# A change to a kernel

A Trainium2 kernel in Tile for eight cores. Each change is traced through the code before it is run; then its result is given, and at the end why.

## The inputs

From the reference program:

~~~python
D_MODEL = 2048
BATCH = 1
SEQ = 512
DEPTH = 1
S5_WIDTH = D_MODEL // 4
S5_GROUP = 16
S5_GROUPS = S5_WIDTH // S5_GROUP
S5_STATE = 64
S5_DT_MIN = 1e-3
S5_DT_MAX = 1e-1
POOL_WIDTH = D_MODEL // 4
POOL_WINDOWS = (2, 4, 8, 16)
POOL_NGROUPS = len(POOL_WINDOWS)
POOL_GROUP = POOL_WIDTH // POOL_NGROUPS
GLA_HEADS = 4
GLA_V_WIDTH = D_MODEL // 2
GLA_K_WIDTH = GLA_V_WIDTH // 2
GLA_DK = GLA_K_WIDTH // GLA_HEADS
GLA_DV = GLA_V_WIDTH // GLA_HEADS
GLA_GATE_RANK = 16
GLA_TAU = 16.0
GLA_CHUNK = 64
MIX_WIDTH = S5_WIDTH + POOL_WIDTH + GLA_V_WIDTH
IN_SPLITS = (S5_WIDTH, POOL_WIDTH, GLA_K_WIDTH, GLA_K_WIDTH, GLA_V_WIDTH, GLA_GATE_RANK, GLA_V_WIDTH)
IN_WIDTH = sum(IN_SPLITS)
D_FF = 5632
CONV_WIDTH = 3
PLE_DIM = 256
EPS = 1e-6
kernel_name = "hymba_s5_pool_gla_hybrid"
~~~

The reference program's inputs, by name, type and shape, before any split over the cores:

~~~text
x: bfloat16 [1, 512, 2048]
p: bfloat16 [1, 1, 512, 256]
norm_mix_w: bfloat16 [1, 2048]
w_in: bfloat16 [1, 2048, 4112]
s5_a_re: bfloat16 [1, 32, 64]
s5_a_im: bfloat16 [1, 32, 64]
s5_log_dt: bfloat16 [1, 32]
s5_b_re: bfloat16 [1, 32, 64, 16]
s5_b_im: bfloat16 [1, 32, 64, 16]
s5_c_re: bfloat16 [1, 32, 16, 64]
s5_c_im: bfloat16 [1, 32, 16, 64]
s5_d: bfloat16 [1, 512]
s5_w_glu: bfloat16 [1, 512, 512]
s5_b_glu: bfloat16 [1, 512]
pool_w: bfloat16 [1, 4, 128, 128]
pool_scale: bfloat16 [1, 512]
gla_w_a2: bfloat16 [1, 16, 512]
gla_b_a: bfloat16 [1, 512]
gla_norm_w: bfloat16 [1, 256]
w_out: bfloat16 [1, 2048, 2048]
norm_ffn_w: bfloat16 [1, 2048]
w_up: bfloat16 [1, 2048, 11264]
conv_w: bfloat16 [1, 3, 5632]
conv_b: bfloat16 [1, 5632]
w_down: bfloat16 [1, 5632, 2048]
norm_ple_w: bfloat16 [1, 2048]
w_ple: bfloat16 [1, 256, 2048]
w_pg: bfloat16 [1, 2048, 2048]
final_norm_w: bfloat16 [2048]
~~~

## The kernel

This version passes the check below. Parts that the changes do not touch are left out, as marked.

~~~python
import math
import ml_dtypes
import numpy as np
import concourse.bass as bass
from concourse import mybir
ALL = ("core_a", "core_b", "hbm")
HEAD = ("core_a", "core_b")
GROUPS = [list(range(8))]
BF = mybir.dt.bfloat16
F32 = mybir.dt.float32
I32 = mybir.dt.int32
U16 = mybir.dt.uint16
AF = mybir.ActivationFunctionType
ALU = mybir.AluOpType
AX = mybir.AxisListType
EPS = 1e-6
D = 2048
FF = 704
def input_shard_spec():
    return {
        "s5_a_re": (None, ALL, None),
        "s5_a_im": (None, ALL, None),
# ... lines 23 to 43 left out
def _bf(a):
    return np.ascontiguousarray(a, dtype=np.float32).astype(ml_dtypes.bfloat16)
def _constants():
# ... lines 47 to 66 left out
    mult = np.concatenate([np.arange(7, -1, -1), np.arange(1, 9), [0.5], 8.0 * np.arange(1, 65)]).astype(np.float32)
    sg = np.where(np.arange(128) < 64, 1.0, -1.0).astype(np.float32)[:, None]
    one = np.ones((128, 1), np.float32)
    c["cf"] = np.concatenate([np.tile(mult, (128, 1)), sg, -0.5 * one, math.pi / 2 * one], axis=1)
# ... lines 71 to 80 left out
NM = 81
def kernel(tc, ins, outs):
    nc = tc.nc
    V, A, P, T = nc.vector, nc.scalar, nc.gpsimd, nc.tensor
# ... lines 85 to 92 left out
    S = nc.sync
    LE, TS = "natural_log_exp_and_others", "silu_and_others"
# ... lines 95 to 98 left out
    ):
        def acc(name, shape=(128, 512), dt=F32):
            return pp.tile(list(shape), dt, name=name, tag="acc", bufs=5)
        def mix(name, shape=(128, 512), dt=F32):
            return pp.tile(list(shape), dt, name=name, tag="mix", bufs=3)
        def tmp(name, shape, dt=F32, bufs=1, tag=None):
            return sp.tile(list(shape), dt, name=name, tag=tag or name, bufs=bufs)
        def mm(out, lhsT, rhs, start, stop, **kw):
            return T.matmul(out, lhsT, rhs, start=start, stop=stop, **kw)
        def allgather(out, in_, n=None):
            with tc.collective(replica_groups=GROUPS, shared_outs=[out], sems=1) as cc:
                (recv,) = cc.sems
                inc = cc.remote_dma_broadcast_einops(out, in_, remote_sem=recv, repeat="R p f -> S p R f")
                cc.wait_inc(recv, inc, acquire=[out])
        ENG = mybir.EngineType
        with tc.manual_schedule(engines={ENG.PE, ENG.DVE, ENG.Activation, ENG.SP}):
            xin = ins["x"][0]
            xtt = [wp.tile([128, 2, D], BF, name=f"xt{h}", tag=f"M{h}") for h in range(2)]
            xt = [xtt[i // 2][:, i % 2, :] for i in range(4)]
            win = wp.tile([128, 16, 656], BF, name="win", tag="R1")
            wsrc = ins["w_in"][0].rearrange("(k p) n -> p k n", p=128)
            head = pid // 2
            def load_win(dst, off, n, pieces):
                st = 16 // pieces
                for i in range(pieces):
                    ks = slice(st * i, st * i + st)
                    s_ = wsrc[:, ks, bass.ds(off, n)] if not isinstance(off, int) else wsrc[:, ks, off:off + n]
                    S.dma_start(out=win[:, ks, dst:dst + n], in_=s_)
# ... lines 127 to 129 left out
            vrc = wp.tile([4, 128], BF, name="vrc")
            V.memset(vrc[:], 0.0)
            wa2 = wp.tile([16, 128], BF, name="wa2")
            ce = wp.tile([64, 960], BF, name="ce")
            cr = tmp("crep", [64, 512], BF, tag="mmsg", bufs=2)
            cst = wp.tile([128, 896], BF, name="cst")
# ... lines 136 to 155 left out
            vra = wp.tile([64, 128], BF, name="vra")
            vrb = wp.tile([64, 128], BF, name="vrb")
            V.memset(vra[:], 0.0)
            V.memset(vrb[:], 0.0)
            ca = wp.tile([128, 256], BF, name="ca")
            cf = wp.tile([128, 84], F32, name="cf")
# ... lines 162 to 167 left out
            ldt = wp.tile([128, 4], BF, name="ldt")
            X0 = wp.tile([128, 4, 16], BF, name="X0")
            Y0 = wp.tile([128, 4, 16], BF, name="Y0")
            craw = wp.tile([64, 2, 128], BF, name="craw")
# ... lines 172 to 184 left out
            poolc = wp.tile([128, 20], F32, name="poolc")
            P.dma_start(out=poolc[:], in_=dram_pool[bass.ds(pidp, 1), :, :].rearrange("o p f -> (o p) f"))
            wglu = wp.tile([64, 8, 64], BF, name="wglu")
            P.dma_start(out=wglu[:], in_=ins["s5_w_glu"][0].rearrange("(r p) c -> p r c", p=64))
            def row(r, n, src):
                S.dma_start(out=vrb[r:r + n, 0:src.shape[-1]], in_=src)
# ... lines 191 to 198 left out
            def wload(out, in_):
                ins = S.dma_start(out=out, in_=in_).ins
                if len(queue) >= 2:
                    tc.add_manual_dep(ins, queue[-2].name, mybir.DependencyInfo(mybir.DependencyClass.Sync, mybir.DependencyReason.DATA), reason="load depth")
                queue.append(ins)
            plw = wp.tile([128, 4, 128], BF, name="plw")
            wload(out=plw[:], in_=ins["pool_w"][0].rearrange("g c d -> c g d"))
            wo = wp.tile([128, 8, 2, 256], BF, name="wo", tag="WO")
            wosrc = ins["w_out"][0]
            wopool = wp.tile([128, 4, 256], BF, name="wopool", tag="wopool")
# ... lines 209 to 212 left out
            xcol = wp.tile([128, 4, 256], BF, name="xcol")
            wload(out=xcol[:], in_=xin[:, bass.ds(pid * 256, 256)].rearrange("(t p) c -> p t c", p=128))
            fnw = wp.tile([128, 256], BF, name="fnw")
            wload(out=fnw[:], in_=ins["final_norm_w"][:].partition_broadcast(128))
            wup = wp.tile([128, 22528], BF, name="wup")
# ... lines 218 to 232 left out
            ptok = wp.tile([128, 4, 256], BF, name="ptok", tag="ptok")
            wload(out=ptok[:], in_=ins["p"][0, 0].rearrange("(t p) c -> p t c", p=128))
            wple = wp.tile([128, 2, 256], BF, name="wple")
            wload(out=wple[:], in_=ins["w_ple"][0].rearrange("(k p) c -> p k c", p=128))
            def rsqrt_pool(out, ss, n, inv):
                v = tmp("rq_v", [128, 4])
                V.tensor_scalar(v[:, 0:n], ss, inv, EPS, ALU.mult, ALU.add)
                P.tensor_tensor(out, v[:, 0:n], neghalf.to_broadcast([128, n]), ALU.pow)
            def rsqrt_dve(out, ss, n, inv):
                v = tmp("rn_v", [128, 8])
                V.tensor_scalar(v[:, 0:n], ss, inv, EPS, ALU.mult, ALU.add)
                i = tmp("rn_i", [128, 8], I32)
                V.tensor_scalar(i[:, 0:n], v[:, 0:n].bitcast(I32), 1, -1, ALU.arith_shift_right, ALU.bitwise_xor)
                V.tensor_scalar_add_int(i[:, 0:n], i[:, 0:n], 0x5F3759E0)
                y = i[:, 0:n].bitcast(F32)
                for it in range(2):
                    a = tmp("rn_a", [128, 8], bufs=2)
                    V.scalar_tensor_tensor(a[:, 0:n], y, -0.5, y, ALU.mult, ALU.mult)
                    V.tensor_tensor(a[:, 0:n], a[:, 0:n], v[:, 0:n], ALU.mult)
                    if it < 1:
                        y2 = tmp("rn_y", [128, 8], bufs=2)
                        o = y2[:, 0:n]
                    else:
                        o = out
                    V.scalar_tensor_tensor(o, a[:, 0:n], 1.5, y, ALU.add, ALU.mult)
                    y = o
            ones_f = wp.tile([128, 128], F32, name="ones_f")
            V.memset(ones_f[:], 1.0)
            ones_b = wp.tile([128, 1], BF, name="ones_b")
            V.memset(ones_b[:], 1.0)
            resett = wp.tile([128, 256], F32, name="resett")
# ... lines 264 to 266 left out
            identft = wp.tile([128, 128], F32, name="identft")
            V.tensor_copy(identft[:], ident)
            identf = identft[:]
            def bcast_mm(name, rs):
                ps = mix(name + "_ps")
                for t in range(2):
                    dg = tmp("bc_dg", [128, 128], bufs=2)
                    V.tensor_scalar(dg[:], identf, rs[:, t:t + 1], None, ALU.mult)
                    mm(ps[:, 128 * t:128 * t + 128], ones_f[:], dg[:], True, True)
                return ps
            def bcast_ev(name, ps):
                out = tmp(name, [128, 256], tag={"rshb1": "g_m"}.get(name))
                (V.tensor_copy if name == "rsxb0" else A.copy)(out[:], ps[:, 0:256])
                return out
            def bcast_tokens(name, rs):
                return bcast_ev(name, bcast_mm(name, rs))
            def run(*gens):
                live = list(gens)
                while live:
                    for g in list(live):
                        if next(g, "end") == "end":
                            live.remove(g)
            xTT = wp.tile([128, 20, 512], BF, name="xTT", tag="WD")
            xT = [xTT[:, 0:16, 256 * h:256 * h + 256] for h in range(2)]
            xsq = xTT[:, 16:20, :].rearrange("p a b -> p (a b)")
            rsx = [wp.tile([128, 2], F32, name=f"rsx{h}") for h in range(2)]
            ssx = [wp.tile([128, 2], F32, name=f"ssx{h}") for h in range(2)]
            rsxb = {}
            xtp = {}
            def head_of(g, n):
                for _ in range(n):
                    next(g)
                    yield
            def square(h, t):
                A.activation(xsq, xt[2 * h + t], AF.Square, accum_out=ssx[h][:, t:t + 1])
            def xtrans(h, kgs, ts_):
                for kg in kgs:
                    if (h, kg) not in xtp:
                        xtp[h, kg] = acc(f"xtp{h}_{kg}", [128, 4, 256], BF)
                    for k in range(4):
                        kk = 4 * kg + k
                        for t in ts_:
                            T.transpose(xtp[h, kg][:, k, 128 * t:128 * t + 128], xt[2 * h + t][:, 128 * kk:128 * kk + 128], ident)
            def xevac_v(h, kg, c):
                n = c.stop - c.start
                V.tensor_tensor(xT[h][:, 4 * kg:4 * kg + 4, c], xtp[h, kg][:, :, c], vA[:, 4 * kg:4 * kg + 4].unsqueeze(2).to_broadcast([128, 4, n]), ALU.mult)
            def xevac_p(h, kg):
                P.tensor_tensor(xT[h][:, 4 * kg:4 * kg + 4, :], xtp[h, kg][:], vA[:, 4 * kg:4 * kg + 4].unsqueeze(2).to_broadcast([128, 4, 256]), ALU.mult)
            def xevac_a(h, kg, ks=range(4)):
                for k in ks:
                    A.activation(xT[h][:, 4 * kg + k, :], xtp[h, kg][:, k, :], AF.Copy, scale=vA[:, 4 * kg + k:4 * kg + k + 1])
            vA = wp.tile([128, 64], F32, name="vA")
            vB = wp.tile([128, 64], F32, name="vB")
            vC = wp.tile([128, 4], F32, name="vC")
            S1 = wp.tile([128, 4, 16], BF, name="S1")
            S2 = wp.tile([128, 4, 16], BF, name="S2")
            r8 = wp.tile([128, 4], F32, name="r8")
            sn = wp.tile([128, 4, NM], F32, name="sn")
            cs = wp.tile([128, 4, NM], F32, name="cs")
            gext = wp.tile([128, 4, 15, 16], BF, name="gext")
            gm2 = wp.tile([128, 4, 8, 16], BF, name="gm2")
            q1 = wp.tile([128, 4, 8, 16], BF, name="q1")
            q2 = wp.tile([128, 4, 8, 16], BF, name="q2")
            hT = wp.tile([128, 2, 4, 128], BF, name="hT")
            dvb = wp.tile([64, 1], BF, name="dvb")
            dv = wp.tile([128, 4], F32, name="dv")
            tz = wp.tile([128, 4, 128], BF, name="tz")
            dvid = tmp("dvid", [128, 4, 128], tag="ygg")
            out_t = wp.tile([128, 4, 4, 8, 16], F32, name="outt", tag="M2")
# ... lines 336 to 345 left out
            def bc(ap, n):
                return ap.unsqueeze(2).to_broadcast([128, 4, n])
            def red(dst, src, k):
                V.tensor_scalar(k, src, 1.0 / (2 * math.pi), 12582912.0, ALU.mult, ALU.add)
                V.tensor_scalar(k, k, 12582912.0, None, ALU.subtract)
                V.scalar_tensor_tensor(dst, k, -6.28125, src, ALU.mult, ALU.add)
                V.scalar_tensor_tensor(dst, k, -(2 * math.pi - 6.28125), dst, ALU.mult, ALU.add)
                V.tensor_scalar(dst, dst, 3.1415925, -3.1415925, ALU.min, ALU.max)
            def outer(e, dst, a, pa, b, pb, op):
                sh = [128, 4, 8, 16]
                o = 0 if e is V else 2
                u1, u2 = out_t[:, o], out_t[:, o + 1]
                e.tensor_tensor(u1, a.unsqueeze(2).to_broadcast(sh), pa.unsqueeze(3).to_broadcast(sh), ALU.mult)
                e.tensor_tensor(u2, b.unsqueeze(2).to_broadcast(sh), pb.unsqueeze(3).to_broadcast(sh), ALU.mult)
                e.tensor_tensor(dst, u1, u2, op)
            def late_vec():
                vbps = mix("vbps", [128, 64], BF)
                T.transpose(vbps[:], vrb[:], ident[0:64, 0:64])
                V.tensor_copy(vB[:], vbps[:])
            def rsxb_make(h):
                rsxb[h] = bcast_tokens(f"rsxb{h}", rsx[h])
            cmt = tmp("cmats", [128, 8, 4])
            A1, A2p, A2n = cmt[:, 0, :], cmt[:, 1, :], cmt[:, 2, :]
            NN = cmt[:, 3:5, :]
            P1, P2 = tmp("cP1", [128, 2, 4]), tmp("cP2", [128, 2, 4])
            FF2 = tmp("cF", [128, 2, 4])
            ZZ = tmp("cZ", [128, 2, 4, 16])
            ZS = tmp("cZS", [128, 2, 4, 16])
            XY = tmp("cXY", [128, 2, 4, 16])
            def tables_pre():
# ... lines 376 to 378 left out
                V.tensor_tensor(den, den, t1, ALU.add)
                V.reciprocal(den, den)
                P.tensor_tensor(A1, are, den, ALU.mult)
                P.tensor_tensor(A2p, aim, den, ALU.mult)
# ... lines 383 to 391 left out
            def tables_em():
                e2, em = sm["e2"], sm["em"]
                V.tensor_scalar(e2, em, -1.0, 1.0, ALU.mult, ALU.add)
                V.reciprocal(e2, e2)
                V.scalar_tensor_tensor(em, em, 2.0, e2, ALU.mult, ALU.mult)
                V.tensor_scalar(sm["r1"], em, 1.0, None, ALU.add)
# ... lines 398 to 414 left out
            def tables_r8():
                P.tensor_tensor(r8[:], sm["r1"], sm["r1"], ALU.mult)
                P.tensor_tensor(r8[:], r8[:], r8[:], ALU.mult)
                P.tensor_tensor(r8[:], r8[:], r8[:], ALU.mult)
            def hT_part(i, eng):
                src = (gext, gm2)[i]
                ps = mix(f"gtp{i}", [128, 4, 128], BF)
                for g in range(4):
                    T.transpose(ps[:, g, :], src[:, g, 0:8, :].rearrange("p s c -> p (s c)"), ident)
                (A.copy if eng is A else V.tensor_copy)(hT[:, i, :, :], ps[:])
            def tz_part():
                tps = mix("tps", [128, 4, 128])
                for g in range(4):
                    for t in range(8):
                        mm(tps[:, g, 16 * t:16 * t + 16], gext[:, g, 7 - t:15 - t, :].rearrange("p s c -> p (s c)"), S1[:, g, :], True, True)
                V.tensor_tensor(tz[:], dvid[:], tps[:], ALU.add)
            Sst = wp.tile([128, 128], F32, name="Sst")
            vst = wp.tile([128, 4, 64], F32, name="vst")
            xc = wp.tile([128, 4, 65], BF, name="xc")
            xs = wp.tile([128, 4, 65], BF, name="xs")
            zp = wp.tile([128, 16 + 512], F32, name="zp")
            P.memset(Sst[:], 0.0)
            P.memset(xc[:, :, 0:1], 0.0)
            P.memset(xs[:, :, 0:1], 0.0)
            P.memset(zp[64:128, 0:16], 0.0)
            hbg = wp.tile([64, 1], F32, name="hbg")
            mg = [wp.tile([128, 8, 516], U16, name=f"mg{h}", tag=f"M{h}") for h in range(2)]
            hg = [wp.tile([128, 8, 516], U16, name=f"hg{h}", tag=("M2", "M0")[h]) for h in range(2)]
            NB = dict(skip_group_check=True)
            pz = {}
            def sp_part(h, k0, k1):
                if k0 == 0:
                    pz["sp", h] = acc(f"psp{h}", [128, 256])
                for k in range(k0, k1):
                    mm(pz["sp", h][:], win[:, k, 384:512], xT[h][:, k, :], k == 0, k == 15)
            def kq_part(h, i):
                if i == 1:
                    pz["kq", h] = acc(f"pkq{h}", [128, 2, 256])
                for k in range(16):
                    mm(pz["kq", h][:, i, :], win[:, k, 128 * i:128 * i + 128], xT[h][:, k, :], k == 0, k == 15)
            def win_part(h, nm, k0=0, k1=16):
                if nm == "sp":
                    ps = acc(f"psp{h}", [128, 256])
                    for k in range(16):
                        mm(ps[:], win[:, k, 384:512], xT[h][:, k, :], k == 0, k == 15)
                elif nm == "vg":
                    ps = acc(f"pvg{h}", [128, 2, 144]) if k0 == 0 else pz["vg", h]
                    for k in range(k0, k1):
                        for t in range(2):
                            mm(ps[:, t, :], xT[h][:, k, 128 * t:128 * t + 128], win[:, k, 512:656], k == 0 and t == 0, k == 15, **NB)
                elif nm == "kq":
                    ps = acc(f"pkq{h}", [128, 2, 256])
                    for i in (1, 0):
                        for k in range(16):
                            mm(ps[:, i, :], win[:, k, 128 * i:128 * i + 128], xT[h][:, k, :], k == 0, k == 15)
                else:
                    ps = acc(f"pr{h}", [128, 256])
                    for k in range(16):
                        mm(ps[:], win[:, k, 256:384], xT[h][:, k, :], k == 0, k == 15)
                pz[nm, h] = ps
            zt = {}
            def evac_sp(h):
                ub = tmp("ub", [64, 256], BF, bufs=2)
                V.tensor_tensor(ub[:], pz["sp", h][0:64, :], rsxb[h][0:64, :], ALU.mult)
                V.tensor_tensor(zp[64:128, 16 + 256 * h:272 + 256 * h], pz["sp", h][64:128, :], rsxb[h][64:128, :], ALU.mult)
                zt["ub", h] = ub
            def evac_vg(h):
                glt = tmp("glt", [128, 2, 16], BF, bufs=2)
                vb = tmp("vb", [128, 2, 128], BF, bufs=2)
                for t in range(2):
                    V.tensor_scalar(glt[:, t, :], pz["vg", h][:, t, 128:144], rsx[h][:, t:t + 1], None, ALU.mult)
                for t in range(2):
                    A.activation(vb[:, t, :], pz["vg", h][:, t, 0:128], AF.Copy, scale=rsx[h][:, t:t + 1])
                zt["glt", h], zt["vb", h] = glt, vb
            def gate(h):
                glt = zt["glt", h]
                gps = mix(f"gps{h}", [16, 256], BF)
                for t in range(2):
                    T.transpose(gps[:, 128 * t:128 * t + 128], glt[:, t, :], ident)
                yield
                glT = tmp("glT", [16, 256], BF)
                V.tensor_copy(glT[:], gps[:])
                yield
                lps = mix(f"lps{h}", [128, 256])
                mm(lps[:], wa2[:], glT[:], True, True)
                ba = vC[:, 1:2]
                yield
                e_ = tmp("g_e", [128, 256])
                m_ = tmp("g_m", [128, 256])
                A.activation(e_[:], lps[:], AF.Abs, bias=ba)
                V.tensor_scalar(m_[:], lps[:], ba, 0.0, ALU.add, ALU.min)
                yield
                A.activation(e_[:], e_[:], AF.Exp, scale=-1.0)
                A.activation(e_[:], e_[:], AF.Ln, bias=1.0)
                yield
                V.tensor_tensor(m_[:], m_[:], e_[:], ALU.subtract)
                b_ = tmp("g_b", [128, 256])
                V.tensor_tensor_scan(b_[:], reset, m_[:], 0.0, ALU.mult, ALU.add)
                eb = tmp("g_eb", [128, 256])
                en = tmp("g_en", [128, 256])
                el = tmp("g_el", [128, 256])
                yield
                b4 = b_[:].rearrange("p (c t) -> p c t", c=4)
                V.tensor_tensor(el[:].rearrange("p (c t) -> p c t", c=4), b4, b4[:, :, 63:64].to_broadcast([128, 4, 64]), ALU.subtract)
                A.activation(en[:], b_[:], AF.Exp, scale=-1.0 / 16)
                A.activation(eb[:], b_[:], AF.Exp, scale=1.0 / 16)
                A.activation(el[:], el[:], AF.Exp, scale=-1.0 / 16)
                yield
                zt["e", h] = (eb, en, el)
                yield
            def s5(h):
                ub = zt["ub", h]
                ups = mix(f"ups{h}", [128, 4, 32])
                uv = ub[:].rearrange("p (j s) -> p s j", s=8)
                for g in range(4):
                    for s in range(8):
                        o = (7 - s) * 16
                        mm(ups[:, g, :], estrip[:, g, o:o + 128], uv[:, s, :], s == 0, s == 7)
                yield
                u2 = tmp("u2", [128, 4, 32], BF)
                A.copy(u2[:], ups[:])
                yield
                hps = mix(f"hps{h}", [128, 2, 4, 32])
                for i in range(2):
                    for g in range(4):
                        mm(hps[:, i, g, :], hT[:, i, g, :], u2[:, g, :], True, True)
                j0 = 32 * h
                ct = cs[:, :, 17 + j0:49 + j0]
                st_ = sn[:, :, 17 + j0:49 + j0]
                yield
                g1 = tmp("s_g1", [128, 4, 32])
                g2 = tmp("s_g2", [128, 4, 32])
                V.tensor_tensor(g1[:], hps[:, 0, :, :], ct, ALU.mult)
                V.tensor_tensor(g2[:], hps[:, 1, :, :], st_, ALU.mult)
                V.tensor_tensor(g1[:], g1[:], g2[:], ALU.add)
                yield
                for g in range(4):
                    init = 0.0 if h == 0 else vst[:, g, j0 - 1:j0]
                    V.tensor_tensor_scan(vst[:, g, j0:j0 + 32], r8[:, g:g + 1].to_broadcast([128, 32]), g1[:, g, :], init, ALU.mult, ALU.add)
                yield
                V.tensor_tensor(xc[:, :, 1 + j0:33 + j0], vst[:, :, j0:j0 + 32], ct, ALU.mult)
                V.tensor_tensor(xs[:, :, 1 + j0:33 + j0], vst[:, :, j0:j0 + 32], st_, ALU.mult)
                yield
                yps = mix(f"yps{h}", [128, 4, 32])
                for g in range(4):
                    mm(yps[:, g, :], tz[:, g, :], u2[:, g, :], True, False)
                    mm(yps[:, g, :], q1[:, g, :, :].rearrange("p s c -> p (s c)"), xc[:, g, j0:j0 + 32], False, False)
                    mm(yps[:, g, :], q2[:, g, :, :].rearrange("p s c -> p (s c)"), xs[:, g, j0:j0 + 32], False, True)
                yield
                sq_ = tmp("s_g1", [128, 4, 32])
                A.activation(sq_[:], yps[:], AF.Square)
                yield
                V.tensor_scalar(sq_[:], sq_[:], 0.044715, 1.0, ALU.mult, ALU.add)
                V.scalar_tensor_tensor(sq_[:], sq_[:], -1.5957691216057308, yps[:], ALU.mult, ALU.mult)
                V.tensor_scalar(sq_[:], sq_[:], 80.0, None, ALU.min)
                yield
                A.activation(sq_[:], sq_[:], AF.Exp)
                yield
                V.tensor_scalar(sq_[:], sq_[:], 1.0, None, ALU.add)
                y2 = tmp("y2", [128, 4, 32], BF)
                V.reciprocal(sq_[:], sq_[:])
                V.tensor_tensor(y2[:], yps[:], sq_[:], ALU.mult)
                yield
                bps = mix(f"bps{h}", [64, 8, 32])
                for t in range(8):
                    for g in range(4):
                        o = 48 - 16 * g
                        mm(bps[:, t, :], bstrip[:, t, o:o + 64], y2[:, g, :], g == 0, g == 3)
                yield
                ym = tmp("ym", [64, 256], BF)
                V.tensor_copy(ym[:].rearrange("p (j t) -> p t j", t=8), bps[:])
                yg = tmp("yg", [64, 8, 256], BF, tag="ygg")
                allgather(yg[:], ym[:])
                yield
                yh = tmp("yh", [64, 256])
                V.tensor_scalar(yh[:], ym[:], 0.5, None, ALU.mult)
                zt["y", h] = (yg, yh)
                yield
            def pooling(h, msg):
                b0 = 16 + 256 * h
                e0 = b0 + 256
                q_ = slice(64, 128)
                w2 = tmp("p_a", [128, 272])
                w4 = tmp("p_b", [128, 272])
                V.tensor_tensor(w2[q_, 2:272], zp[q_, b0 - 14:e0], zp[q_, b0 - 15:e0 - 1], ALU.add)
                yield
                V.scalar_tensor_tensor(w4[q_, 4:272], w2[q_, 2:270], poolc[q_, 0:1], w2[q_, 4:272], ALU.mult, ALU.add)
                yield
                V.scalar_tensor_tensor(w2[q_, 8:272], w4[q_, 4:268], poolc[q_, 1:2], w4[q_, 8:272], ALU.mult, ALU.add)
                yield
                V.scalar_tensor_tensor(w4[q_, 16:272], w2[q_, 8:264], poolc[q_, 2:3], w2[q_, 16:272], ALU.mult, ALU.add)
                yield
                V.scalar_tensor_tensor(msg[q_, 256:512], w4[q_, 16:272], poolc[q_, 3:4], zp[q_, b0:e0], ALU.mult, ALU.subtract)
                if h == 0:
                    V.tensor_tensor(w2[q_, 0:16], w4[q_, 16:32], poolc[q_, 4:20], ALU.mult)
                    V.tensor_tensor(msg[q_, 256:272], w2[q_, 0:16], zp[q_, 16:32], ALU.subtract)
                yield
            def gla_k(h):
                eb, en, el = zt["e", h]
                kd = tmp("kd", [128, 256], BF)
                kk = tmp("kk", [128, 256], BF)
                ks = tmp("ks", [128, 256])
                V.tensor_tensor(ks[:], pz["kq", h][:, 1, :], rsxb[h][:], ALU.mult)
                V.tensor_tensor(kk[:], ks[:], el[:], ALU.mult)
                V.tensor_tensor(kd[:], ks[:], en[:], ALU.mult)
                zt["k", h] = (kd, kk)
                yield
                kps = mix(f"kps{h}", [128, 2, 128], BF)
                for t in range(2):
                    T.transpose(kps[:, t, :], kk[:, 128 * t:128 * t + 128], ident)
                yield
                kkT = tmp("kkT", [128, 2, 128], BF)
                A.copy(kkT[:], kps[:])
                zt["kT", h] = kkT
                yield
            def gla_q(h):
                qd = tmp("qd", [128, 256], BF)
                qs = tmp("qs", [128, 256])
                V.tensor_tensor(qs[:], pz["kq", h][:, 0, :], rsxb[h][:], ALU.mult)
                V.scalar_tensor_tensor(qd[:], qs[:], 128.0 ** -0.5, zt["e", h][0][:], ALU.mult, ALU.mult)
                zt["gla", h] = (qd, zt["k", h][0], zt["kT", h])
                yield
            def gla_out(h, msg):
                rb = rsxb[h]
                eb, en, el = zt["e", h]
                qd, kd, kkT = zt["gla", h]
                vb = zt["vb", h]
                sps = mix(f"sps{h}", [128, 2, 128])
                scT = tmp("scT", [128, 2, 128], BF)
                for t in range(2):
                    mm(sps[:, t, :], kd[:, 128 * t:128 * t + 128], qd[:, 128 * t:128 * t + 128], True, True)
                yield
                V.tensor_tensor(scT[:], sps[:], gmask.unsqueeze(1).to_broadcast([128, 2, 128]), ALU.mult)
                yield
                vps_ = [mix(f"kvp{h}_{e}", [128, 2, 128]) for e in range(2)]
                for c in range(4):
                    t, o = c // 2, 64 * (c % 2)
                    mm(vps_[c % 2][:, t, :], kkT[o:o + 64, t, :], vb[o:o + 64, t, :], True, True)
                yield
                ops = mix(f"ops{h}", [128, 256])
                for t in range(2):
                    mm(ops[:, 128 * t:128 * t + 128], vb[:, t, :], scT[:, t, :], t == 0, False, **NB)
                yield
                for c in range(4):
                    if h + c > 0:
                        sb = tmp("sb", [128, 128], BF, bufs=4)
                        A.copy(sb[:], Sst[:])
                        mm(ops[:, 64 * c:64 * c + 64], sb[:], qd[:, 64 * c:64 * c + 64], False, c == 3, **NB)
                        yield
                    if h == 0 or c < 3:
                        V.scalar_tensor_tensor(Sst[:], Sst[:], eb[:, 64 * c + 63:64 * c + 64], vps_[c % 2][:, c // 2, :], ALU.mult, ALU.add)
                yield
                sr = tmp("sr", [128, 256])
                V.tensor_tensor(sr[:], pz["r", h][:], rb[:], ALU.mult)
                A.activation(sr[:], sr[:], AF.Silu)
                yield
                osq = tmp("osq", [128, 256], BF)
                A.activation(osq[:], ops[:], AF.Square)
                yield
                V.scalar_tensor_tensor(msg[:, 0:256], ops[:], vC[:, 0:1], sr[:], ALU.mult, ALU.mult)
                qps = mix(f"qps{h}", [128, 2])
                for t in range(2):
                    mm(qps[:, t:t + 1], osq[:, 128 * t:128 * t + 128], ones_b[:], True, True)
                yield
                V.tensor_copy(msg[:, 512:516].bitcast(F32), qps[:])
                yield
            def glu(h, msg, msgr):
                yg, yh = zt["y", h]
                lup = mix(f"lup{h}", [64, 256])
                for r in range(8):
                    mm(lup[:], wglu[:, r, :], yg[:, r, :], r == 0, r == 7)
                yield
                gt = tmp("gt", [64, 256], tag="ks")
                A.activation(gt[:], lup[:], AF.Tanh, bias=hbg[:], scale=0.5)
                yield
                V.scalar_tensor_tensor(msg[0:64, 256:512], gt[:], 1.0, yh[:], ALU.add, ALU.mult)
                allgather(mg[h][:], msgr[:])
                yield
            def pooled_weights():
                pps = mix("pps", [128, 4, 128], BF)
                for g in range(4):
                    T.transpose(pps[:, g, :], plw[:, g, :], ident)
                plT = wp.tile([128, 4, 128], BF, name="plT")
                for g in range(4):
                    A.activation(plT[:, g, :], pps[:, g, :], AF.Copy, scale=vB[:, 35 + g:36 + g])
                for r2 in range(4):
                    ps = mix(f"wps{r2}", [128, 2, 256])
                    for e in range(2):
                        r = 2 * r2 + e
                        mm(ps[64:128, e, :], plT[:, r2, 64 * e:64 * e + 64], wopool[:, r2, :], True, True)
                    A.copy(wo[64:128, 2 * r2:2 * r2 + 2, 1, :], ps[64:128, :, :])
            hres = wp.tile([128, 4, 256], F32, name="hres")
            def transpose_out(msg, src, e, wcol):
                ps = mix("top", [128, 2, 128])
                for c in range(2):
                    T.transpose(ps[:, c, :], src[:, 128 * c:128 * c + 128], identf)
                for c in range(2):
                    V.tensor_scalar(msg[:, 256 * c + 128 * e:256 * c + 128 * e + 128], ps[:, c, :], vB[:, wcol + c:wcol + c + 1], None, ALU.mult)
            def sumsq_into(msg, src, e):
                junk = tmp("junk", [128, 256], BF)
                A.activation(junk[:], src, AF.Square, accum_out=msg[:, 512 + 2 * e:514 + 2 * e].bitcast(F32))
            wst = {}
            def wout_rh(h):
                G = mg[h][:].bitcast(BF)
                ss = tmp("m_ss", [128, 2, 4])
                part = G[:, :, 512:516].bitcast(F32).rearrange("p (g e) t -> p t g e", e=2)
                V.tensor_tensor(ss[:], part[:, :, :, 0], part[:, :, :, 1], ALU.add)
                rh = tmp("m_rh", [128, 2, 4])
                rsqrt_dve(rh[:].rearrange("p a b -> p (a b)"), ss[:].rearrange("p a b -> p (a b)"), 8, 1.0 / 256)
                msgr = tmp("hmsg", [128, 516], U16, bufs=2)
                wst[h] = (rh, msgr)
            def wout_mm(h, e):
                G = mg[h][:].bitcast(BF)
                t = 2 * h + e
                tok = lambda c: slice(256 * c + 128 * e, 256 * c + 128 * e + 128)
                pr = mix(f"wor{t}", [128, 256])
                for r in range(8):
                    mm(pr[:], G[:, r, tok(1)], wo[:, r, 1, :], r == 0, r == 7)
                ph = [acc(f"woh{t}_{i}", [128, 2, 256]) for i in range(2)]
                for g in range(4):
                    for r in range(2):
                        mm(ph[g // 2][:, g % 2, :], G[:, 2 * g + r, tok(0)], wo[:, 2 * g + r, 0, :], r == 0, r == 1)
                wst[h, e] = (pr, ph)
            def wout_comb(h, e):
                t = 2 * h + e
                rh, msgr = wst[h]
                pr, ph = wst[h, e]
                ht = hres[:, t, :]
                V.tensor_tensor(ht, pr[:], xcol[:, t, :], ALU.add)
                for g in range(4):
                    V.scalar_tensor_tensor(ht, ph[g // 2][:, g % 2, :], rh[:, e, g:g + 1], ht, ALU.mult, ALU.add)
                msg = msgr[:].bitcast(BF)
                transpose_out(msg, ht, e, 39)
                sumsq_into(msg, ht, e)
            def wout_send(h):
                allgather(hg[h][:], wst[h][1][:])
            fg0 = wp.tile([128, 3, 8, 512], BF, name="fg0", tag="R1")
# ... lines 752 to 755 left out
            halo = wp.tile([128, 6, 2], F32, name="halo")
            P.memset(halo[:], 0.0)
            def token_rs(G, name):
                ss = tmp("t_ss", [128, 2])
                V.tensor_reduce(ss[:], G[:, :, 512:516].bitcast(F32).rearrange("p r t -> p t r"), AX.X, ALU.add)
                rs = tmp(name, [128, 2])
                rsqrt_dve(rs[:], ss[:], 2, 1.0 / D)
                return rs
            fmt = {}
            rshb = {}
            def up_rs(h):
                rs = token_rs(hg[h][:].bitcast(BF), "rsh")
                rshb[h] = bcast_tokens(f"rshb{h}", rs)
            upps = {}
            def up_mm(h, i):
                G = hg[h][:].bitcast(BF)
                ps = acc(f"up{h}_{i}", [128, 2, 256])
                o = 128 * (i % 2)
                cols = ((o, 256 + o), (o, 256 + o), (0, 256) if i == 4 else (128,))[i // 2]
                for n, c in enumerate(cols):
                    for k in range(16):
                        mm(ps[:, n, :], wupv[i // 2][:, k, c:c + 128], G[:, k // 2, 256 * (k % 2):256 * (k % 2) + 256], k == 0, k == 15)
                upps[h, i] = ps
            def up_ev(h, i):
# ... lines 780 to 794 left out
                gc = tmp("u_c", [128, 256], tag=("u_c0", "u_c1")[i % 2])
                A.activation(gc[q, :], gt[q, 2:258], AF.Identity, bias=wc[3], scale=wc[2])
                V.scalar_tensor_tensor(gc[q, :], gt[q, 1:257], wc[1], gc[q, :], ALU.mult, ALU.add)
                V.scalar_tensor_tensor(gc[q, :], gt[q, 0:256], wc[0], gc[q, :], ALU.mult, ALU.add)
# ... lines 799 to 809 left out
            fgt = [wp.tile([128, 4, 256], BF, name=f"fgt{h}", tag=("wopool", "ptok")[h]) for h in range(2)]
            h2g = [wp.tile([128, 8, 516], U16, name=f"h2g{h}", tag=("M1", "M2")[h]) for h in range(2)]
            plps = {}
            pT = wp.tile([128, 2, 512], BF, name="pT")
            def ple_t():
                for k in range(2):
                    ps = mix(f"ptp{k}", [128, 512], BF)
                    for t in range(4):
                        T.transpose(ps[:, 128 * t:128 * t + 128], ptok[:, t, 128 * k:128 * k + 128], ident)
                    A.copy(pT[:, k, :], ps[:])
            dst = {}
            def ple_mm(h):
                plp = mix(f"plp{h}", [128, 2, 256])
                plps[h] = plp
                for e in range(2):
                    t = 2 * h + e
                    for k in range(2):
                        mm(plp[:, e, :], pT[:, k, 128 * t:128 * t + 128], wple[:, k, :], k == 0, k == 1)
            def fgt_copy(h):
                tail = fg[h][2][:, :, 256:512].rearrange("p (m e) t -> p m e t", e=2)
                A.copy(fgt[h][0:64, :, :], tail[0:64, :, 0, :])
                A.copy(fgt[h][64:128, :, :], tail[64:128, :, 1, :])
            def down_mm(h, tiles, wd):
                F = fg[h]
                if 0 in tiles:
                    dst[h] = [acc(f"dn{h}_{e}", [128, 256]) for e in range(2)]
                ps = dst[h]
                for i in tiles:
                    for r in range(8 if i < 5 else 4):
                        for e in range(2):
                            c = slice(128 * e, 128 * e + 128)
                            lhs = F[i // 2][:, r, 256 * (i % 2) + 128 * e:256 * (i % 2) + 128 * e + 128] if i < 5 else fgt[h][:, r, c]
                            mm(ps[e][:], lhs, wd[:, 8 * i + r, :], i == 0 and r == 0, i == 5 and r == 3)
            def down_comb(h):
                msgr = tmp("hmsg", [128, 516], U16, bufs=2)
                msg = msgr[:].bitcast(BF)
                for e in range(2):
                    ht = hres[:, 2 * h + e, :]
                    V.tensor_tensor(ht, dst[h][e][:], ht, ALU.add)
                    transpose_out(msg, ht, e, 41)
                    sumsq_into(msg, ht, e)
                allgather(h2g[h][:], msgr[:])
                for e in range(2):
                    ht = hres[:, 2 * h + e, :]
                    V.scalar_tensor_tensor(ht, plps[h][:, e, :], 0.5, ht, ALU.mult, ALU.add)
            pgst = {}
            def pg_head(h, wpg):
                G = h2g[h][:].bitcast(BF)
                pss = []
                for e in range(2):
                    ps = acc(f"pg{h}_{e}", [128, 256])
                    for k in range(16):
                        o = 256 * (k % 2) + 128 * e
                        mm(ps[:], G[:, k // 2, o:o + 128], wpg[:, k, :], k == 0, k == 15)
                    pss.append(ps)
                rs = token_rs(G, "rsp")
                V.tensor_scalar(rs[:], rs[:], 0.5, None, ALU.mult)
                for e in range(2):
                    t = 2 * h + e
                    g_ = tmp("pg_g", [128, 256], tag=("g_b", "g_el")[e])
                    A.activation(g_[:], pss[e][:], AF.Tanh, scale=rs[:, e:e + 1])
                    V.scalar_tensor_tensor(g_[:], plps[h][:, e, :], 0.5, g_[:], ALU.mult, ALU.mult)
                    V.tensor_tensor(g_[:], g_[:], hres[:, t, :], ALU.add)
                    msgr = tmp("omsg", [128, 258], U16, bufs=2)
                    msg = msgr[:].bitcast(BF)
                    junk = tmp("junk", [128, 256], BF)
                    A.activation(junk[:], g_[:], AF.Square, accum_out=msg[:, 256:258].bitcast(F32))
                    V.tensor_tensor(msg[:, 0:256], g_[:], fnw[:], ALU.mult)
                    allgather(ogv[:, t, :, :], msgr[:])
            def pg_tail(h):
                for e in range(2):
                    t = 2 * h + e
                    og = ogv[:, t, :, :].bitcast(BF)
                    ss = tmp("o_ss", [128, 1])
                    V.tensor_reduce(ss[:], og[:, :, 256:258].bitcast(F32).rearrange("p r t -> p t r"), AX.X, ALU.add)
                    ro = tmp("o_rs", [128, 1], bufs=2)
                    rsqrt_dve(ro[:], ss[:], 1, 1.0 / D)
                    ot = otv[:, e, :, :]
                    A.activation(ot[:, 5:8, :], og[:, 5:8, 0:256], AF.Copy, scale=ro[:])
                    V.tensor_scalar(ot[:, 0:5, :], og[:, 0:5, 0:256], ro[:], None, ALU.mult)
                    S.dma_start(out=outs[0][0][128 * t:128 * t + 128, :], in_=ot.rearrange("p r c -> p (r c)"))
            full = slice(0, 256)
            pre, pim = md["pre"], md["pim"]
            xb, yb = XY[:, 0], XY[:, 1]
            A.preload_act_table_set(LE)
            xtrans(0, range(4), (0,))
            square(0, 0)
            V.tensor_copy(vra[32:40, 64:128], vra[32:40, 0:64])
            vaps = mix("vaps", [128, 64], BF)
            T.transpose(vaps[:], vra[:], ident[0:64, 0:64])
            V.tensor_copy(vA[:], vaps[:])
            xtrans(0, range(4), (1,))
            A.activation(sm["dt"], ldt[:], AF.Exp)
            V.tensor_tensor(sm["th"], aim, sm["dt"], ALU.mult)
            V.tensor_tensor(sm["xre"], are, sm["dt"], ALU.mult)
            V.tensor_tensor(md["rp"], mult[:, 0:16].unsqueeze(1).to_broadcast([128, 4, 16]), bc(sm["xre"], 16), ALU.mult)
            square(0, 1)
            A.activation(md["rp"], md["rp"], AF.Exp)
            A.preload_act_table_set(TS)
            A.activation(sm["em"], sm["xre"], AF.Tanh, scale=0.5)
            red(sm["th"], sm["th"], redk4[:])
            V.tensor_tensor(sn[:], mult.unsqueeze(1).to_broadcast([128, 4, NM]), bc(sm["th"], NM), ALU.mult)
            red(sn[:], sn[:], redk[:])
            A.activation(cs[:], sn[:], AF.Abs)
            A.activation(sn[:], sn[:], AF.Sin)
            A.activation(cs[:], cs[:], AF.Sin, scale=-1.0, bias=hpi)
            A.preload_act_table_set(LE)
            rv0 = tmp("rq_v", [128, 4])
            V.tensor_scalar(rv0[:, 0:2], ssx[0][:], 1.0 / D, EPS, ALU.mult, ALU.add)
            with tc.high_priority():
                P.tensor_tensor(rsx[0][:], rv0[:, 0:2], neghalf.to_broadcast([128, 2]), ALU.pow)
            tables_pre()
            xevac_v(0, 0, full)
            tables_em()
            tables_r8()
            P.memset(gext[:, :, 8:15, :], 0.0)
            sp_part(0, 0, 4)
            rsxb_ps = bcast_mm("rsxb0", rsx[0])
            tables_f()
            xevac_a(0, 1)
            xevac_a(0, 2)
            sp_part(0, 4, 12)
            rsxb[0] = bcast_ev("rsxb0", rsxb_ps)
            xevac_a(0, 3)
            outer(V, gext[:, :, 0:8, :], xb, pre[:, :, 0:8], yb, pim[:, :, 0:8], ALU.add)
            sp_part(0, 12, 16)
            cps = mix("cps", [128, 2, 64], BF)
            for i in range(2):
                T.transpose(cps[:, i, :], craw[:, i, :], ident[0:64, 0:64])
            vcps = mix("vcps", [128, 4], BF)
            T.transpose(vcps[:], vrc[:], ident[0:4, 0:4])
            evac_sp(0)
            V.tensor_scalar(S1[:].rearrange("p g c -> p (g c)"), cps[:, 0, :], sgn, None, ALU.mult)
            V.tensor_scalar(S2[:].rearrange("p g c -> p (g c)"), cps[:, 1, :], -1.0, None, ALU.mult)
            V.tensor_copy(vC[:], vcps[:])
            V.tensor_copy(dvb[:], vC[0:64, 3:4])
            hT_part(0, A)
            outer(P, q1[:], S1[:], pre[:, :, 8:16], S2[:], pim[:, :, 8:16], ALU.add)
            outer(V, gm2[:], xb, pim[:, :, 0:8], yb, pre[:, :, 0:8], ALU.subtract)
            g_s5 = s5(0)
            next(g_s5)
            next(g_s5)
            win_part(0, "vg", 0, 8)
            dps = mix("dps", [128, 4])
            for g in range(4):
                mm(dps[:, g:g + 1], rep[:, g, :], dvb[:], True, True)
            V.tensor_copy(dv[:], dps[:])
            P.tensor_tensor(dvid[:], identf.unsqueeze(1).to_broadcast([128, 4, 128]), dv[:].unsqueeze(2).to_broadcast([128, 4, 128]), ALU.mult)
            outer(P, q2[:], S2[:], pre[:, :, 8:16], S1[:], pim[:, :, 8:16], ALU.subtract)
            hT_part(1, A)
            win_part(0, "vg", 8, 16)
            next(g_s5)
            evac_vg(0)
            g_gate = gate(0)
            run(head_of(g_s5, 2), head_of(g_gate, 2))
            tz_part()
            V.tensor_scalar(hbg[:], vC[0:64, 2:3], 0.5, None, ALU.mult)
            kq_part(0, 1)
            run(head_of(g_s5, 1), head_of(g_gate, 1))
            run(g_gate, head_of(g_s5, 4))
            msgr0 = tmp("mmsg", [128, 516], U16, bufs=2)
            msg0 = msgr0[:].bitcast(BF)
            g_k = gla_k(0)
            next(g_k)
            kq_part(0, 0)
            run(g_s5)
            run(g_k)
            run(gla_q(0))
            A.preload_act_table_set(TS)
            g_out = gla_out(0, msg0)
            run(head_of(g_out, 3))
            win_part(0, "r")
            g_pool = pooling(0, msg0)
            run(g_out, g_pool)
            xtrans(1, (0, 1), (0, 1))
            run(glu(0, msg0, msgr0))
            A.preload_act_table_set(LE)
            xevac_v(1, 0, full)
            xevac_a(1, 1)
            xtrans(1, (2, 3), (0, 1))
            xevac_v(1, 2, full)
            xevac_a(1, 3)
            square(1, 0)
            square(1, 1)
            sp_part(1, 0, 16)
            late_vec()
            pooled_weights()
            rsqrt_dve(rsx[1][:], ssx[1][:], 2, 1.0 / D)
            rsxb_make(1)
            evac_sp(1)
            wout_rh(0)
            win_part(1, "vg")
            wout_mm(0, 0)
            wout_comb(0, 0)
            wout_mm(0, 1)
            g_s5 = s5(1)
            run(head_of(g_s5, 2))
            wout_comb(0, 1)
            wout_send(0)
            run(head_of(g_s5, 1))
            evac_vg(1)
            kq_part(1, 1)
            run(g_s5, gate(1))
            kq_part(1, 0)
            wd = wp.tile([128, 44, 256], BF, name="wd", tag="WD")
            dsrc = ins["w_down"][0].rearrange("(r x) c -> r x c", r=8)
            for i in range(5):
                wload(out=wd[:, 8 * i:8 * i + 8, :], in_=dsrc[:, 128 * i:128 * i + 128, :].rearrange("r p c -> p r c"))
            dtail = dsrc[:, 640:704, :].rearrange("(m e) q c -> e q m c", e=2)
            for e in range(2):
                wload(out=wd[64 * e:64 * e + 64, 40:44, :], in_=dtail[e])
            run(gla_k(1))
            run(gla_q(1))
            win_part(1, "r")
            msgr1 = tmp("mmsg", [128, 516], U16, bufs=2)
            msg1 = msgr1[:].bitcast(BF)
            A.preload_act_table_set(TS)
            up_mm(0, 0)
            up_rs(0)
            run(gla_out(1, msg1), pooling(1, msg1))
            up_ev(0, 0)
            run(glu(1, msg1, msgr1))
            up_mm(0, 1)
            up_ev(0, 1)
            up_mm(0, 2)
            up_ev(0, 2)
            wout_rh(1)
            wout_mm(1, 0)
            wout_mm(1, 1)
            up_mm(0, 3)
            wout_comb(1, 0)
            up_ev(0, 3)
            up_mm(0, 4)
            wout_comb(1, 1)
            wout_send(1)
            wpg = wp.tile([128, 16, 256], BF, name="wpg", tag="WO")
            wload(out=wpg[:], in_=ins["w_pg"][0].rearrange("(k p) c -> p k c", p=128))
            up_ev(0, 4)
            up_mm(0, 5)
            up_ev(0, 5)
            up_mm(1, 0)
            up_rs(1)
            up_ev(1, 0)
            ple_t()
            for i in range(1, 6):
                up_mm(1, i)
                up_ev(1, i)
            fgt_copy(0)
            down_mm(0, range(6), wd)
            ple_mm(0)
            ple_mm(1)
            down_mm(1, (0, 1), wd)
            down_comb(0)
            fgt_copy(1)
            down_mm(1, (2, 3, 4, 5), wd)
            fin = wp.tile([128, 12352], U16, name="fin", tag="R1")
            ogv = fin[:, 0:8256].rearrange("p (t r c) -> p t r c", t=4, r=8)
            otv = fin[:, 8256:12352].bitcast(BF).rearrange("p (t r c) -> p t r c", t=2, r=8)
            down_comb(1)
            pg_head(0, wpg)
            pg_head(1, wpg)
            pg_tail(0)
            pg_tail(1)
~~~

## The check

Each version is built for the chip and then run in the instruction-level simulator with its race detector on. The run must end, and the outputs must be finite and agree with the reference within bounds. A version can fail by a data race, a semaphore race, a deadlock, NaN or inf, wrong values, a read of memory that it has not written, or a refusal by the build. The simulator fills memory that was never written with NaN and refuses most reads of bytes that still belong to an earlier tile. Tile gives a tile its slot at its first write; tiles of one tag take their slots in the order in which the code first writes them, while other ready work may be reordered; a deadlock over slots is found when the kernel is built.

## Change 1, to the kernel above

~~~diff
--- before.py
+++ after.py
@@ -572,8 +572,7 @@
                 yield
                 V.tensor_scalar(sq_[:], sq_[:], 1.0, None, ALU.add)
                 y2 = tmp("y2", [128, 4, 32], BF)
-                V.reciprocal(sq_[:], sq_[:])
-                V.tensor_tensor(y2[:], yps[:], sq_[:], ALU.mult)
+                P.tensor_tensor(y2[:], yps[:], sq_[:], ALU.divide)
                 yield
                 bps = mix(f"bps{h}", [64, 8, 32])
                 for t in range(8):
@@ -960,42 +959,50 @@
             win_part(0, "vg", 8, 16)
             next(g_s5)
             evac_vg(0)
+            square(1, 0)
             g_gate = gate(0)
             run(head_of(g_s5, 2), head_of(g_gate, 2))
             tz_part()
             V.tensor_scalar(hbg[:], vC[0:64, 2:3], 0.5, None, ALU.mult)
+            next(g_gate)
             kq_part(0, 1)
-            run(head_of(g_s5, 1), head_of(g_gate, 1))
-            run(g_gate, head_of(g_s5, 4))
+            next(g_s5)
+            next(g_gate)
+            next(g_s5)
+            next(g_gate)
+            kq_part(0, 0)
+            next(g_s5)
+            next(g_gate)
+            next(g_s5)
+            next(g_gate)
+            win_part(0, "r")
+            next(g_s5)
+            run(g_gate)
             msgr0 = tmp("mmsg", [128, 516], U16, bufs=2)
             msg0 = msgr0[:].bitcast(BF)
             g_k = gla_k(0)
             next(g_k)
-            kq_part(0, 0)
-            run(g_s5)
+            xtrans(1, (0, 1), (0, 1))
+            square(1, 1)
+            next(g_s5)
             run(g_k)
             run(gla_q(0))
+            run(g_s5)
             A.preload_act_table_set(TS)
-            g_out = gla_out(0, msg0)
-            run(head_of(g_out, 3))
-            win_part(0, "r")
             g_pool = pooling(0, msg0)
-            run(g_out, g_pool)
-            xtrans(1, (0, 1), (0, 1))
+            run(gla_out(0, msg0), g_pool)
+            xevac_a(1, 0)
+            xtrans(1, (2, 3), (0, 1))
             run(glu(0, msg0, msgr0))
             A.preload_act_table_set(LE)
-            xevac_v(1, 0, full)
-            xevac_a(1, 1)
-            xtrans(1, (2, 3), (0, 1))
-            xevac_v(1, 2, full)
-            xevac_a(1, 3)
-            square(1, 0)
-            square(1, 1)
-            sp_part(1, 0, 16)
-            late_vec()
-            pooled_weights()
             rsqrt_dve(rsx[1][:], ssx[1][:], 2, 1.0 / D)
             rsxb_make(1)
+            xevac_v(1, 1, full)
+            xevac_a(1, 2)
+            xevac_v(1, 3, full)
+            late_vec()
+            sp_part(1, 0, 16)
+            pooled_weights()
             evac_sp(1)
             wout_rh(0)
             win_part(1, "vg")
~~~

### Trace

1. Hunks in order.
- Hunk 1, in `s5`: `V.reciprocal(sq_)` and `V.tensor_tensor(y2, yps, sq_, ALU.mult)` become one `P.tensor_tensor(y2[:], yps[:], sq_[:], ALU.divide)`. It touches `yps` (tag "mix"), `sq_` (tag "s_g1") and `y2`. It runs for h = 0 and h = 1.
- Hunk 2, first part: `square(1, 0)` moves ahead of the gate. `kq_part(0, 1)`, `kq_part(0, 0)` and `win_part(0, "r")` are placed between single steps of `g_s5` and `g_gate`. This touches acc tiles pkq0 and pr0, and mix tiles lps0 and yps0.
- Hunk 2, second part: `xtrans(1, (0, 1), (0, 1))` and `square(1, 1)` move before the rest of `gla_k`, and the rest of `g_s5` moves after `gla_q`. This touches xtp1_0, xtp1_1, kps0, bps0 and `ssx[1]`.
- Hunk 2, third part: `gla_out` runs whole with pooling. xevac (1,0) goes to A, (1,1) to V, (1,2) to A and (1,3) to V. `rsqrt_dve`, `rsxb_make`, `late_vec`, `sp_part` and `pooled_weights` are reordered.

2. Hunk 1, operands. Where does each operand of the new instruction live? `P` is bound by `V, A, P, T = nc.vector, nc.scalar, nc.gpsimd, nc.tensor`, so the instruction goes to GpSimd. Its output is `y2 = tmp("y2", [128, 4, 32], BF)` and its second input `sq_` is also a `tmp`. Both come from `sp`, which also holds tiles that DMAs and collectives use.
The first input is `yps = mix(f"yps{h}", [128, 4, 32])`, allocated by `pp.tile(..., tag="mix", bufs=3)`. The statement that opens `pp` is left out. However, `yps` is the output of `mm(yps[:, g, :], tz[:, g, :], u2[:, g, :], True, False)` and of two further accumulating matmuls, and `mm` is `T.matmul`. TensorE writes only to PSUM, so `yps` is a PSUM tile whatever the hidden line says.

3. Is a GpSimd read of PSUM legal? The Trainium skill's PSUM page says GpSimd has no read or write port to PSUM, and that any GpSimd operation with a PSUM operand fails the compiler's BIR verifier. No printed line copies `yps` to SBUF before the divide: the preceding lines are `A.activation(sq_[:], yps[:], AF.Square)`, the V steps on `sq_`, and `A.activation(sq_[:], sq_[:], AF.Exp)`. The operand passed is `yps[:]` itself. An explicit `nc.gpsimd` call leaves no engine choice that could move it to VectorE.

4. Might printed passing code show that such a read is tolerated? `xevac_p` has the same shape, `P.tensor_tensor(xT..., xtp[h, kg][:], ...)`, with a PSUM input. No printed line calls it: the xevac calls, both old and new, are `xevac_v` and `xevac_a`. The other printed P compute calls take no `mix` or `acc` tile: among their operands are `A1`, `are`, `den`, `r8`, `sm`, `S1`, `pre`, `out_t`, `identf`, `dv` and `neghalf`. `dv` is first copied from PSUM by `V.tensor_copy(dv[:], dps[:])`, which is exactly the bounce the new line lacks. Thus nothing printed executes a P read of PSUM, and the rule of step 3 decides. Whether GpSimd accepts `ALU.divide` is something the Trainium skill does not say, and nothing hangs on it.

5. Hunk 2, generator counts. Does any step use a value before its producer? `g_s5` has 14 yields. Two `next` calls and a third take it through hps; `head_of(g_s5, 2)` covers g1 and the scan (5). The single calls give xc (6), yps (7), Square (8), the V polynomial (9), Exp after `win_part(0, "r")` (10), and the divide after `square(1, 1)` (11). `run(g_s5)` finishes bps, the gather and `yh`.
`g_gate` gives 2, then lps (3), Abs (4), Exp/Ln (5), scan (6) and the exponentials (7), and `run(g_gate)` sets nothing further. `zt["e", 0]` is set in step 7, before `gla_k(0)` starts. `tz_part()` writes `tz` before yps reads it. Every name is ready in time.

6. Hunk 2, mix slots, three buffers. Can the new order lock? First writes run hps0, gps0, tps, lps0, yps0, kps0, bps0. lps0 needs hps0, read in s5 step 4, already issued. yps0 needs gps0, read by the `glT` copy. kps0 needs tps, read by the `tz` add. bps0 needs lps0, read in gate step 4. Each last reader is issued earlier than the writer that needs its slot, so no cycle appears.

7. Hunk 2, acc slots, five buffers. xtp0_0 to xtp0_3 and psp0 fill them. pvg0, pkq0, pr0 and xtp1_0 take the four xtp0 slots, whose evacuations `xevac_v(0, 0, full)` and `xevac_a(0, 1..3)` come earlier. xtp1_1 takes psp0's slot, read by `evac_sp(0)`. xtp1_2 takes pvg0's, read by `evac_vg(0)`; xtp1_3 takes pkq0's, read by `gla_k` and `gla_q`. psp1 takes pr0's, read in `gla_out(0)`. pvg1 takes xtp1_0's, read by `xevac_a(1, 0)`. The readers precede the writers throughout.

8. Hunk 2, remaining dependencies. Is `ssx[1]` complete before use? `square(1, 0)` and `square(1, 1)` write both columns before `rsqrt_dve(rsx[1][:], ssx[1][:], 2, 1.0 / D)`. `xsq` occupies `xTT[:, 16:20, :]`, apart from `xT[1]`, which lies in planes 0 to 15.
All four kg of half 1 are evacuated before `sp_part(1, 0, 16)`. `late_vec()` writes `vB` before `pooled_weights()` and `wout_comb` read it. `yg` shares tag "ygg" with `dvid`, whose last read is in `tz_part`, long before the gather.

9. Activation tables. All Exp and Ln of `s5(0)` and `gate(0)` come before `A.preload_act_table_set(TS)`; Silu and Tanh of `gla_out` and `glu` come after it. This order holds.

10. Weighing. The reordering hunk shows no fault in slots, names or tables. The one fault is in hunk 1: GpSimd given a PSUM tile as an input, with no dependence on schedule, since the operand is fixed in the code and the line is traced for both halves. Such an operand is refused before any simulated step could give a race or a wrong value. The forecast is that the build rejects the kernel at the divide in `s5`.

Verdict before the run: the build refuses it (chance of passing: 3 in 100).

### Result

The version was refused by the build.

~~~text
AssertionError: tensor_tensor on nc.gpsimd: divide with in0 dt.float32, in1 dt.float32 and out dt.bfloat16 has no Pool-engine datapath: with a floating-point out the Pool engine runs only pow, or add, subtract and mult on floating-point inputs (neuron-cc: NCC_IBIR766 "the Pool engine only supports pow/add/subtract/mult for float TensorTensor", or NCC_IXCG966 / NCC_IXCG083 when in0 is a 32- or 64-bit integer); use nc.vector.tensor_tensor
~~~

## Trying a fix

The message refuses `P.tensor_tensor(y2[:], yps[:], sq_[:], ALU.divide)`, added by hunk 1 in `s5`. Its in0 is `yps`, float32; its in1 is `sq_`, float32 by the default of `tmp`; its out is `y2`, bfloat16. In a `tensor_tensor` with a floating-point out, Pool runs only pow, or add, subtract and mult on floating-point inputs, so divide has no datapath. Step 4 left the operation aside. Step 3 names a separate defect of the same line: `yps` is a matmul output in PSUM, which Pool cannot read. A repair that keeps the single instruction needs an engine that divides and also reaches PSUM. Changing the operation alone would leave the PSUM read. VectorE, which the message points to, meets both needs and keeps the single instruction. No other printed line uses `ALU.divide`, and the unused `xevac_p` is never called.

~~~diff
--- before.py
+++ after.py
@@ -573,5 +573,5 @@
                 V.tensor_scalar(sq_[:], sq_[:], 1.0, None, ALU.add)
                 y2 = tmp("y2", [128, 4, 32], BF)
-                P.tensor_tensor(y2[:], yps[:], sq_[:], ALU.divide)
+                V.tensor_tensor(y2[:], yps[:], sq_[:], ALU.divide)
                 yield
                 bps = mix(f"bps{h}", [64, 8, 32])
~~~

VectorE reads `yps` as its only PSUM input and writes `y2` to SBUF, so both objections to the Pool line go. `sq_` stays positive and finite, being one plus an exponential of at most 80. The first risk is that the build also refuses divide in a VectorE `tensor_tensor`. The second is a fault in hunk 2 that the early refusal hid, although steps 5 to 9 hold on names, slots and tables. A pass is likely. Chance of passing: 82 in 100.

The patched version stopped with an error in the simulator.

~~~text
concourse.bass_interp.WorkerFailure: Worker process crashed during simulation: 1 (exit code 1), 2 (exit code 1), 3 (exit code 1), 4 (exit code 1), 5 (exit code 1), 6 (exit code 1), 7 (exit code 1), 8 (exit code 1)
Worker 1 raised NotImplementedError: DVE TensorTensor wait:S[DVE_88]>=86 out=[dt.bfloat16@y2_738_set:[[128, 128], [1, 128]]] in=[dt.float32@yps0_647_set:[[128, 128], [1, 128]], dt.float32@s_g1_678_set:[[128, 128], [1, 128]]] op=AluOpType.divide  update:S[DVE_88]++1 layer=timed_kernel: divide has no VectorE implementation on trn2 (neuron-cc rejects it); use GpSimd
(The other workers' errors are in this exception's `raised`, and on stderr.)
~~~

### A second try, on top of the first

The first try named the Pool fault rightly, but its patch fell short: it took VectorE's ability to divide from the message's hint. The build now succeeds, and the simulator stops at the moved instruction. Worker 1 reports a DVE TensorTensor with out `y2` in bfloat16, inputs `yps0` and `s_g1` in float32, and op divide, which has no VectorE implementation on trn2. `s_g1` is the tag of `sq_`, and `yps0` marks the half h = 0. The other workers crashed too, but their errors are not printed. The message's hint of GpSimd does not help: the first message refused that divide, and `yps` lies in PSUM. The quotient therefore has to be made without `ALU.divide`, by an engine that reaches PSUM. `V.reciprocal` on `sq_`, then a VectorE multiply by `yps`, is the printed form that passed. Hunk 2 stays whole.

~~~diff
--- before.py
+++ after.py
@@ -573,5 +573,6 @@
                 V.tensor_scalar(sq_[:], sq_[:], 1.0, None, ALU.add)
                 y2 = tmp("y2", [128, 4, 32], BF)
-                V.tensor_tensor(y2[:], yps[:], sq_[:], ALU.divide)
+                V.reciprocal(sq_[:], sq_[:])
+                V.tensor_tensor(y2[:], yps[:], sq_[:], ALU.mult)
                 yield
                 bps = mix(f"bps{h}", [64, 8, 32])
~~~

Both operations ran in the passing kernel on these same tiles, so no unsupported operation remains in `s5`, and VectorE's queue order keeps the reciprocal ahead of the multiply. No tile or slot is added. What remains open is hunk 2: the build has accepted its slot order, but the simulator stopped in the first half, so a race or a wrong value beyond that point could still appear. Steps 5 to 9 find its producers ahead of its readers. Chance of passing: 90 in 100.

The patched version passed the check.

The pass confirms that `V.reciprocal` and an `ALU.mult` cure the fault; the patched version was not run on a chip. Hunk 1's single instruction and its move to Pool are given up; hunk 2 stays. "VectorE ... meets both needs" is false: it has no divide. "Has to be made ... by an engine that reaches PSUM" is too strong, as `yps` could be copied out first. That `xevac_p` is "never called" is a guess at left-out lines; no printed line calls it. "VectorE's queue order keeps the reciprocal ahead of the multiply" is true only of their order of issue: by the Trainium skill's VectorE page it does not make a read of the result just written safe, and it is Tile that tracks this dependence and supplies the wait.

## Why change 1 failed

The first refusal gives the rule that decides the case: in a `tensor_tensor` with a floating-point output Pool runs only pow, or add, subtract and mult on floating-point inputs. The first try's run adds the second: on trn2 a VectorE `tensor_tensor` has no divide either. Before the change, `V.reciprocal` and a VectorE multiply kept these lines clear of both rules, and of the PSUM page's ban on PSUM operands for GpSimd, which no message tested.

On a chip. The build refuses this version, so no program exists and nothing reaches a chip.

The trace in hindsight. The outcome was right, but by another cause: steps 3 and 10 blamed the PSUM operand `yps`, while the message names the operator. Step 4 is false in its last clause: "nothing hangs on it" was said of `ALU.divide`, the very point refused. Step 10's "The one fault" is false: divide is a fault of its own. Step 5 is false in "`zt["e", 0]` is set in step 7" and "`run(g_gate)` sets nothing further": `gate` has eight yields, `zt["e", h]` is set in the eighth segment, and `run(g_gate)` executes it, still before `gla_k(0)` starts. The slot order in steps 6 and 7 also stands in the patched version, which passed.

To carry over. When a change moves an elementwise operation to GpSimd, check the operator and the dtypes against what Pool runs (in a `tensor_tensor` with a floating-point output: pow, or add, subtract and mult on floating-point inputs), as well as whether any operand is in PSUM. Check the operator again before moving it to VectorE, whose `tensor_tensor` has no divide on trn2.
